# A change to a kernel

A Trainium2 kernel in Tile for eight cores. Each change is traced through the code before it is run; then its result is given, and at the end why.

## The inputs

From the reference program:

~~~python
D_MODEL = 1024
BATCH = 1
SEQ = 256
DEPTH = 2
HEAD_DIM = 64
MLA_HEADS = 4
MLA_Q_LORA = 256
MLA_KV_LORA = 128
MLA_NOPE = 64
MLA_ROPE = 32
MLA_V = 64
DIL_HEADS = 6
DIL_PATTERNS = ((128, 1), (512, 4), (2048, 16))
NSA_HEADS = 6
NSA_KV_GROUPS = 2
NSA_CMP_BLOCK = 32
NSA_CMP_STRIDE = 16
NSA_CMP_HIDDEN = 256
NSA_SEL_BLOCK = 64
NSA_TOP_N = 16
NSA_WINDOW = 512
Q_BLOCK = 128
MIX_WIDTH = (MLA_HEADS + DIL_HEADS + NSA_HEADS) * HEAD_DIM
D_FF = ((8 * D_MODEL // 3 + 255) // 256) * 256
ROPE_THETA = 10000.0
LN_EPS = 1e-5
RMS_EPS = 1e-6
NEG_INF = -1e30
FORCE_SCORE = 1e4
IN_SPLITS = (
    MLA_Q_LORA, MLA_KV_LORA, MLA_ROPE,
    DIL_HEADS * HEAD_DIM, DIL_HEADS * HEAD_DIM, DIL_HEADS * HEAD_DIM,
    NSA_HEADS * HEAD_DIM,
) + (NSA_KV_GROUPS * HEAD_DIM,) * 6 + (NSA_HEADS * 3,)
IN_WIDTH = sum(IN_SPLITS)
kernel_name = 'hybrid_mla_dilated_nsa_macaron_deepnorm'
_drawn_inputs = setup_float32
def setup_float32(seed: int = 0) -> dict:
    key = jax.random.key(0)
    k = jax.random.split(key, 14)
    beta = (8 * DEPTH) ** -0.25
    def nrm(kk, shape, scale):
        return jax.random.normal(kk, shape, jnp.float32) * scale
    return {
        'x': nrm(k[0], (BATCH, SEQ, D_MODEL), 1.0),
        'ffn_w_in': nrm(k[1], (DEPTH, 2, D_MODEL, 2 * D_FF), D_MODEL ** -0.5),
        'ffn_w_out': nrm(k[2], (DEPTH, 2, D_FF, D_MODEL), beta * D_FF ** -0.5),
        'ln_gain': 1.0 + nrm(k[3], (DEPTH, 3, D_MODEL), 0.02),
        'ln_bias': nrm(k[4], (DEPTH, 3, D_MODEL), 0.02),
        'w_in': nrm(k[5], (DEPTH, D_MODEL, IN_WIDTH), D_MODEL ** -0.5),
        'w_out': nrm(k[6], (DEPTH, MIX_WIDTH, D_MODEL), beta * MIX_WIDTH ** -0.5),
        'mla_q_norm': 1.0 + nrm(k[7], (DEPTH, MLA_Q_LORA), 0.02),
        'mla_kv_norm': 1.0 + nrm(k[8], (DEPTH, MLA_KV_LORA), 0.02),
        'mla_w_uq': nrm(k[9], (DEPTH, MLA_Q_LORA, MLA_HEADS * (MLA_NOPE + MLA_ROPE)), MLA_Q_LORA ** -0.5),
        'mla_w_ukv': nrm(k[10], (DEPTH, MLA_KV_LORA, MLA_HEADS * (MLA_NOPE + MLA_V)), MLA_KV_LORA ** -0.5),
        'nsa_cmp_pos': nrm(k[11], (DEPTH, 2, NSA_CMP_BLOCK, HEAD_DIM), 0.1),
        'nsa_cmp_w1': nrm(k[12], (DEPTH, 2, NSA_CMP_BLOCK * HEAD_DIM, NSA_CMP_HIDDEN),
                          (NSA_CMP_BLOCK * HEAD_DIM) ** -0.5),
        'nsa_cmp_w2': nrm(k[13], (DEPTH, 2, NSA_CMP_HIDDEN, HEAD_DIM), NSA_CMP_HIDDEN ** -0.5),
    }
def setup_float32(seed=0):
    import zlib
    import numpy as np
    out = dict(_drawn_inputs(seed))
    spreads = {}
    factors = {'mla_q_norm': 8.0, 'mla_kv_norm': 8.0, 'nsa_cmp_pos': 7.023}
    for name, (base, spread) in spreads.items():
        noise = np.random.default_rng([zlib.crc32(name.encode()), seed]).standard_normal(out[name].shape)
        drawn = base * np.exp(spread * noise) if base else spread * noise
        out[name] = __import__('jax').numpy.asarray(drawn.astype(out[name].dtype))
    for name, factor in factors.items():
        out[name] = (out[name] * factor).astype(out[name].dtype)
    return out
def setup_inputs():
    return {k: jnp.asarray(v).astype(jnp.bfloat16) for k, v in setup_float32(0).items()}
~~~

## The kernel

This version passes the check below. Parts that the changes do not touch are left out, as marked.

~~~python
import numpy as np
import ml_dtypes
import concourse.bass as bass
from concourse import mybir
BF = mybir.dt.bfloat16
F32 = mybir.dt.float32
H = mybir.dt.float16
ACT = mybir.ActivationFunctionType
OP = mybir.AluOpType
AX = mybir.AxisListType
ENG = mybir.EngineType
NC = 8
S = 256
D = 1024
T = 32
U = 16
HID = 352
MT = ((0, 128), (128, 128), (256, 96))
NEG = -1e30
ALPHA = 4.0 ** 0.25
GROUPS = [list(range(NC))]
SET_LN = "natural_log_exp_and_others"
SET_TANH = "exp_and_others"
def input_shard_spec():
    return {
        "ffn_w_out": (None, None, ("core_a", "core_b", "hbm"), None),
        "nsa_cmp_w1": (None, "hbm", None, ("core_a", "core_b")),
        "nsa_cmp_pos": (None, "hbm", None, None),
    }
def _const_tables():
    r64 = np.zeros((128, 128), np.float32)
    r32 = np.zeros((128, 128), np.float32)
    for m in range(128):
        d = m % 64
        if d < 32:
            r64[m + 32, m] = -1.0
        else:
            r64[m - 32, m] = 1.0
        d = m % 32
        if d < 16:
            r32[m + 16, m] = -1.0
        else:
            r32[m - 16, m] = 1.0
    sel = np.zeros((128, 128), np.float32)
# ... lines 45 to 88 left out
def kernel(tc, ins, outs):
    with (
        tc.sbuf_pool(name="wts", bufs=1) as wp,
        tc.sbuf_pool(name="fw", bufs=2) as fwp,
        tc.sbuf_pool(name="act", bufs=2) as ap_,
        tc.sbuf_pool(name="one", bufs=1) as one,
        tc.sbuf_pool(name="pk", bufs=3) as pk,
        tc.psum_pool(name="ps", bufs=7) as pp,
        tc.psum_pool(name="pw", bufs=1) as pw,
        tc.manual_schedule(),
    ):
        _body(tc, ins, outs, wp, fwp, ap_, one, pk, pp, pw)
def _body(tc, ins, outs, wp, fwp, ap_, one, pk, pp, pw):
# ... lines 102 to 112 left out
    def after(later, earlier):
        tc.add_manual_dep(
            later.ins,
            earlier.ins.name,
            mybir.DependencyInfo(mybir.DependencyClass.Sync, mybir.DependencyReason.DATA),
            reason="bulk load behind an exchange",
        )
    def ps(dt=F32, w=512):
        return pp.tile([128, w], dt, name="ps", tag="ps")
    nc.scalar.preload_act_table_set(SET_TANH)
    ident_t = wp.tile([128, 128], BF, name="ident")
    dma(out=ident_t[:], in_=ident_d[:, :])
    ident = ident_t[:]
    xn = wp.tile([128, 2, D], BF, name="xn")
    dma(out=xn[:], in_=x_d.rearrange("(a p) f -> p a f", p=128))
    def load_ffn(l, f, first=False):
        wi = fwp.tile([128, 8, 704], BF, name="wi")
        wo = fwp.tile([128, 3, D], BF, name="wo")
        src = ins["ffn_w_in"][l, f]
        insts = []
        n = 4 if first else 2
        q = 8 // n
        for h in range(n):
# ... lines 136 to 148 left out
    W = {}
    G = {}
    W[0, 0], _ = load_ffn(0, 0, True)
    xo_n = wp.tile([32, D], BF, name="xo_n")
    dma(out=xo_n[:], in_=x_d[bass.ds(pid * T, T), :])
    ftab = wp.tile([128, 4 * T + 16], F32, name="ftab")
    btab = wp.tile([128, 544], BF, name="btab")
    ct = wp.tile([128, 4, 128], BF, name="ct")
    rows = wp.tile([102, 128], BF, name="rows")
# ... lines 158 to 161 left out
    posr = wp.tile([32, 128], BF, name="posr")
# ... lines 163 to 171 left out
    def load_attn(l):
# ... lines 173 to 175 left out
        def ld(nm, c0, c1, n=2):
            t = wp.tile([128, 8, c1 - c0], BF, name=nm)
            q = 8 // n
            for h in range(n):
                insts.append(
                    dma(
                        out=t[:, q * h : q * h + q, :],
                        in_=wl[h * q * 128 : (h + 1) * q * 128, c0:c1].rearrange("(k p) f -> p k f", p=128),
                    )
                )
            a[nm] = t
        ld("wC", 1952, 2738, 4)
        ld("wB", 800, 1568, 4)
        ld("wD", 416, 800)
        ld("wE", 1568, 1952)
        ld("wA", 0, 416)
        a["w1"] = wp.tile([128, 16, 64], BF, name="w1")
        insts.append(dma(out=a["w1"][:], in_=ins["nsa_cmp_w1"][l, 0].rearrange("(j p) f -> p j f", p=128)))
        a["uk"] = wp.tile([128, 512], BF, name="uk")
        insts.append(dma(out=a["uk"][:], in_=ins["mla_w_ukv"][l]))
        a["uq"] = wp.tile([128, 2, 384], BF, name="uq")
        insts.append(dma(out=a["uq"][:], in_=ins["mla_w_uq"][l].rearrange("(k p) f -> p k f", p=128)))
        a["w2"] = wp.tile([64, 2, 4, 64], BF, name="w2")
        for v in range(2):
            insts.append(dma(out=a["w2"][:, v, :, :], in_=ins["nsa_cmp_w2"][l, v].rearrange("(q p) f -> p q f", p=64)))
        a["wo"] = wp.tile([128, 8, D], BF, name="awo")
# ... lines 202 to 211 left out
    eps_ln = wp.tile([128, 1], F32, name="eps_ln")
    eps_rms = wp.tile([128, 1], F32, name="eps_rms")
    nc.gpsimd.memset(eps_ln[:], 1e-5)
    nc.gpsimd.memset(eps_rms[:], 1e-6)
    ones = wp.tile([128, 4, 128], BF, name="ones")
# ... lines 217 to 219 left out
    identh = wp.tile([128, 128], H, name="identh")
    nc.vector.tensor_copy(identh[:], ident)
    qident = wp.tile([128, 128], BF, name="qident")
    nc.vector.tensor_scalar(qident[:], ident, 0.25, None, op0=OP.mult)
    xT = [ap_.tile([128, 8, 8, U], H, name=f"xT{h}") for h in range(2)]
    def x_chunk(kq):
        p_ = ps(BF, 1024)
        for c in range(2):
            for a in range(2):
                nc.tensor.transpose(
                    p_[:, c * 256 + a * 128 : c * 256 + a * 128 + 128],
                    xn[:, a, (2 * kq + c) * 128 : (2 * kq + c + 1) * 128],
                    ident,
                )
        src = p_[:, 0:512].rearrange("p (c r h t) -> p h r c t", c=2, h=2, t=U)
        nc.vector.tensor_copy(xT[0][:, :, 2 * kq : 2 * kq + 2, :], src[:, 0])
        nc.scalar.copy(xT[1][:, :, 2 * kq : 2 * kq + 2, :], src[:, 1])
    warm_t = wp.tile([128, 512], BF, name="warm")
    nc.gpsimd.memset(warm_t[:], 0.0)
    w_ = pw.tile([128, 512], F32, name="warm_ps")
    def warm(n):
        for _ in range(n):
            mm(w_[:], lhsT=warm_t[:, 0:128], rhs=warm_t[:], start=True, stop=True, skip_group_check=True)
    warm(14)
    class Exchange:
        def __init__(self, *dsts):
            self.dsts = dsts
            self.guard = tc.collective(replica_groups=GROUPS, shared_outs=list(dsts), sems=len(dsts))
            self.inc = {}
        def __enter__(self):
            self.cc = self.guard.__enter__()
            return self
        def __exit__(self, *exc):
            return self.guard.__exit__(*exc)
        def send(self, i, src, pattern="R p f -> S p R f", kind="repeat"):
            self.inc[i] = self.cc.remote_dma_broadcast_einops(
                self.dsts[i], src, remote_sem=self.cc.sems[i], **{kind: pattern}
            )
        def wait(self, i):
            self.cc.wait_inc(self.cc.sems[i], self.inc[i], acquire=[self.dsts[i]])
    def ffn(W_, xT, xo, l, j, mode, first=None, mid=None):
# ... lines 261 to 264 left out
        def f1(h, m, ks):
            if (h, m) not in f:
                if first:
                    b = f[1 - h, m][0] if (1 - h, m) in f else ps()
                    f[h, m] = (b, 256 * h)
                else:
                    f[h, m] = (ps(), 0)
            b, o = f[h, m]
# ... lines 273 to 283 left out
        def silu(h, m):
            n = MT[m][1]
            b, o = f[h, m]
            g, u = b[:n, o : o + 128], b[:n, o + 128 : o + 256]
            th = ap_.tile([128, 128], F32, name="th")
            nc.scalar.activation(th[:n, :], g, ACT.Tanh, scale=0.5)
            sg = ap_.tile([128, 128], F32, name="sg")
            nc.vector.scalar_tensor_tensor(sg[:n, :], th[:n, :], 1.0, g, op0=OP.add, op1=OP.mult)
            hid[h, m] = ap_.tile([128, 128], H, name=f"h{h}{m}")
            ev = nc.vector.tensor_tensor(hid[h, m][:n, :], sg[:n, :], u, op=OP.mult)
            if (h, m) == (0, 2):
                hid["ev"] = ev
# ... lines 296 to 310 left out
        def f2_send(h):
            snd = ap_.tile([128, 8, 8, U], H, name=f"snd{h}")
            for i in range(2):
                src = y[h][i][:].rearrange("p (c r t) -> p r c t", c=4, t=U)
                dst = snd[:, :, 4 * i : 4 * i + 4, :]
                ev = (nc.scalar.copy if i else nc.vector.tensor_copy)(dst, src)
            ex.send(h, snd[:].rearrange("p r c t -> p r (c t)"), "R p S f -> S p R f", "rearrange")
            fev.append(ev)
        def summed(r):
            z = ps()
            for i in range(8):
                mm(z[:, 0:128], lhsT=qident[:], rhs=r[:, i, :], start=(i == 0), stop=(i == 7))
            return z[:, 0:128].rearrange("p (c t) -> p c t", t=U)
        if mode == "attn":
            xhl = ap_.tile([128, 8, 2, T], H, name="xhl")
            xb, xl = xhl[:, :, 0, :], xhl[:, :, 1, :]
            hv = lambda t, h: t[:, :, h * U : (h + 1) * U]
        else:
            xb = ap_.tile([128, 2, 8, U], H, name="xb")
            xl = None
            hv = lambda t, h: t[:, h]
        rcv = [ap_.tile([128, 8, 8 * U], H, name=f"rcv{h}") for h in range(2)]
        views = [t[:] for t in rcv]
        if mode == "gather":
            dst = [ap_.tile([128, 8, 8, U], H, name=f"xT{h}") for h in range(2)]
            views += [t[:].rearrange("p r c t -> p r (c t)") for t in dst]
        elif mode == "out":
            dst = [wp.tile([128, 8, D], BF, name=f"oa{h}", tag="awo" if h else "wC") for h in range(2)]
            views += [t[:U] for t in dst]
        new = None if first else ap_.tile([128, 2, 8, U], F32, name="xo")
        with Exchange(*views) as ex:
            def send_x(h):
                if mode == "gather":
                    ex.send(2 + h, xb[:, h].rearrange("p c t -> p (c t)"))
                elif mode == "out":
                    ex.send(2 + h, finish_out(xb, h)[:])
            gens = [
                ln_stages(
                    (lambda h=h: summed(rcv[h])), xo, new, hv(xb, h), h, l, j, hv(xl, h) if xl is not None else None
                )
                for h in range(2)
            ]
            if first:
# ... lines 354 to 373 left out
                ex.wait(1)
                warm(2)
                z = ps()
                for h in range(2):
                    for i in range(8):
                        mm(z[:, h * 128 : h * 128 + 128], lhsT=qident[:], rhs=rcv[h][:, i, :], start=(i == 0), stop=(i == 7))
                v = lambda t: t.rearrange("p c (h t) -> p h c t", h=2)
                gen = ln_full(z, xo_box[0], v(xb), l, j, v(xl))
                next(gen)
                warm(5)
                next(gen)
                new = next(gen)
            else:
                for m in range(3):
                    f1(0, m, range(8))
# ... lines 389 to 403 left out
                next(gens[0])
                warm(2)
                next(gens[0])
                warm(1)
                next(gens[1])
                warm(2)
                next(gens[0])
                if mode == "gather":
                    send_x(0)
                next(gens[1])
                if mode != "out":
                    warm(3 if mode == "gather" else 6)
                    if mode == "attn":
                        next(gens[0])
                else:
                    send_x(0)
                next(gens[1])
# ... lines 421 to 430 left out
        if mode == "out":
            for h in range(2):
                dma(out=out[0].rearrange("(r h t) f -> h t r f", h=2, t=U)[h], in_=dst[h][:U])
            return
        return new, xhl if mode == "attn" else None, dst if mode == "gather" else None, [hid["ev"]] + fev
    lnev = []
    def ln_full(z, xo, xb, l, j, want_lo=None):
        def hct(ap):
            return ap.rearrange("p (h c t) -> p h c t", h=2, t=U)
        zf = ap_.tile([128, 256], F32, name="zf")
        zz = ap_.tile([128, 4, 8, U], BF, name="zz")
# ... lines 442 to 457 left out
        def bc(ap):
            return ap.rearrange("p (h t) -> p h t", t=U).unsqueeze(2).broadcast_to([128, 2, 8, U])
        msq = ap_.tile([128, T], F32, name="msq")
        var = ap_.tile([128, T], F32, name="var")
        rstd = ap_.tile([128, T], F32, name="rstd")
        xc = ap_.tile([128, 2, 8, U], F32, name="xc")
# ... lines 464 to 473 left out
        nc.vector.tensor_tensor(xc[:], xc[:], bc(rstd[:]), op=OP.mult)
        lnev.append(nc.vector.tensor_tensor(xb, xc[:], bb, op=OP.add))
        yield
        xo_n = ap_.tile([128, 2, 8, U], F32, name="xo")
        nc.vector.tensor_tensor(xo_n[:], xc[:], bb, op=OP.add)
        if want_lo is not None:
            nc.vector.tensor_tensor(want_lo, xo_n[:], xb, op=OP.subtract)
        yield xo_n
    def ln_stages(z, xo, xo_n, xb, h, l, j, want_lo=None):
        zf = ap_.tile([128, 8, U], F32, name=f"zf{h}")
        zz = ap_.tile([128, 8, 2, U], BF, name=f"zz{h}")
# ... lines 485 to 497 left out
        msq = ap_.tile([128, U], F32, name=f"msq{h}")
        var = ap_.tile([128, U], F32, name=f"var{h}")
        rstd = ap_.tile([128, U], F32, name=f"rstd{h}")
        nc.scalar.activation(msq[:], st[:, 0:U], ACT.Square)
        xc = ap_.tile([128, 8, U], F32, name=f"xc{h}")
# ... lines 503 to 506 left out
        nc.scalar.activation(rstd[:], var[:], ACT.Exp, scale=-0.5)
        i = (l * 3 + j) * 8
        gb = gains[:, i : i + 8].unsqueeze(2).broadcast_to([128, 8, U])
        bb = gains[:, 48 + i : 56 + i].unsqueeze(2).broadcast_to([128, 8, U])
        nc.vector.tensor_tensor(xc[:], xc[:], gb, op=OP.mult)
        yield
        nc.vector.tensor_tensor(xc[:], xc[:], rstd[:].unsqueeze(1).broadcast_to([128, 8, U]), op=OP.mult)
        lnev.append(nc.vector.tensor_tensor(xb, xc[:], bb, op=OP.add))
        yield
        nc.vector.tensor_tensor(xo_n[:, h], xc[:], bb, op=OP.add)
        if want_lo is not None:
            nc.vector.tensor_tensor(want_lo, xo_n[:, h], xb, op=OP.subtract)
        yield
    def ln_mid(z, xo, l, j):
        xb = ap_.tile([128, 2, 8, U], H, name="xb")
        dst = [ap_.tile([128, 8, 8, U], H, name=f"xT{h}") for h in range(2)]
        with Exchange(*[t[:].rearrange("p r c t -> p r (c t)") for t in dst]) as ex:
            gen = ln_full(z, xo, xb[:], l, j)
            next(gen)
            next(gen)
            for h in range(2):
                ex.send(h, xb[:, h].rearrange("p c t -> p (c t)"))
            nc.scalar.preload_act_table_set(SET_TANH)
            warm(12)
            xo = next(gen)
            ex.wait(0)
            ex.wait(1)
        return xo, dst
    def finish_out(xb, h):
        on = wp.tile([U, D], BF, name=f"on{h}", tag="wE" if h else "wD")
        for q in range(2):
            op_ = ps(H, 1024)
            for c in range(4):
                nc.tensor.transpose(op_[:U, c * 128 : (c + 1) * 128], xb[:, h, 4 * q + c, :], identh[:])
            (nc.scalar.copy if q else nc.vector.tensor_copy)(on[:, 512 * q : 512 * q + 512], op_[:U, 0:512])
        return on
    def proj(dst, wt, c0, x_, n=128):
        for k in range(8):
            mm(dst, lhsT=wt[:, k, c0 : c0 + n], rhs=x_[:, k, :], start=(k == 0), stop=(k == 7), skip_group_check=True)
    def proj2(dst, wt, c0, x_, n=128):
        for k in range(8):
            mm(
                dst.rearrange("p (a t) -> p a t", t=T),
                lhsT=wt[:, k, c0 : c0 + n],
                rhs=x_[:, k],
                start=(k == 0),
                stop=(k == 7),
                skip_group_check=True,
            )
    def attention(l, a, xhl, evs):
        wA, wB, wC, wD, wE = (a[n] for n in ("wA", "wB", "wC", "wD", "wE"))
        def sl(b, i, n=1):
            return b[:, i * T : (i + n) * T]
        def s2(ap):
            return ap
        TB = one.tile([128, 8, T], H, name="TB")
        KB = one.tile([128, 5, 8, T], H, name="KB")
        VB = one.tile([128, 5, 8, T], H, name="VB")
        LB = one.tile([128, 4, 8, T], H, name="LB")
        CB = one.tile([64, 8, 32], H, name="CB")
        with Exchange(TB[:], KB[:], VB[:], LB[:], CB[:]) as ex:
            return attention_body(l, a, xhl, evs, wA, wB, wC, wD, wE, sl, s2, TB, KB, VB, LB, CB, ex)
    def attention_body(l, a, xhl, evs, wA, wB, wC, wD, wE, sl, s2, TB, KB, VB, LB, CB, ex):
        cst = {}
        xb = xhl[:, :, 0, :]
        kb_ = ps()
        proj(s2(sl(kb_, 3)), wC, 256, xb)
        proj(s2(sl(kb_, 4)), wC, 512, xb)
        for i in range(3):
            proj(s2(sl(kb_, i)), wB, i * 128, xb)
        n = 5 * T
        kbs = pk.tile([128, 7 * T], H, name="kbs")
        nc.scalar.copy(kbs[:, :n], kb_[:, :n])
        t1 = pk.tile([128, 7 * T], F32, name="t1")
        t2 = pk.tile([128, 7 * T], F32, name="t2")
        nc.vector.tensor_tensor(t1[:, :n], kb_[:, :n], cosT[:, T : 6 * T], op=OP.mult)
        b0 = ps()
        proj(s2(sl(b0, 0)), wC, 0, xb)
        proj(s2(sl(b0, 1)), wC, 128, xb)
        rp = ps()
        mm(rp[:, :n], lhsT=r64, rhs=kbs[:, :n], start=True, stop=True, skip_group_check=True)
        g0 = one.tile([128, 8, T], H, name="g0")
        nc.scalar.copy(
            g0[:].rearrange("p (q v) t -> p v q t", v=2),
            b0[:, 0 : 2 * T].rearrange("p (v t) -> p v t", v=2).unsqueeze(2).broadcast_to([128, 2, 4, T]),
        )
        g1 = one.tile([128, 5 * T], H, name="g1")
        nc.vector.tensor_tensor(t2[:, :n], rp[:, :n], sinT[:, T : 6 * T], op=OP.mult)
        evs.append(nc.vector.tensor_tensor(g1[:], t1[:, :n], t2[:, :n], op=OP.add))
        ex.send(1, g1[:].rearrange("p (c t) -> p c t", t=T), "R p c t -> S p c R t")
        ex.send(0, g0[:], "R p S f -> S p R f", "rearrange")
        sq = pk.tile([128, 3 * T], H, name="sq")
        kph = pk.tile([32, 3, T], H, name="kph")
        rs = pk.tile([128, 2 * T], F32, name="rs")
        g2 = one.tile([128, 4 * T], H, name="g2")
        u1 = pk.tile([128, T], F32, name="u1")
        u2 = pk.tile([128, T], F32, name="u2")
        cn = pk.tile([128, 3, T], F32, name="cn")
        def lat_kr():
            lat = cst["lat"] = ps()
            proj2(lat[:, 0 : 2 * T], wA, 256, xhl)
            kr = cst["kr"] = ps()
            proj2(kr[0:32, 0 : 2 * T], wA, 384, xhl, 32)
        def lat_kr_c():
            lat, kr = cst["lat"], cst["kr"]
            nc.scalar.copy(cn[:, 0, :], lat[:, T : 2 * T])
            nc.vector.tensor_copy(kph[:, 0:2, :], kr[0:32, 0 : 2 * T].rearrange("p (a t) -> p a t", t=T))
            nc.vector.tensor_tensor(cn[:, 0, :], lat[:, 0:T], cn[:, 0, :], op=OP.add)
            nc.vector.tensor_tensor(kph[:, 2, :], kr[0:32, 0:T], kph[:, 0, :], op=OP.subtract)
            nc.scalar.activation(sq[:, 0:T], cn[:, 0, :], ACT.Square)
        def lat_mid():
            lat, kr = cst["lat"], cst["kr"]
            mm(lat[:, 2 * T : 3 * T], lhsT=o128, rhs=sq[:, 0:T], start=True, stop=True, skip_group_check=True)
            for j, r_ in ((2, sel), (3, rr)):
                for i in range(3):
                    mm(
                        kr[:, j * T : (j + 1) * T],
                        lhsT=r_[0:32, :],
                        rhs=kph[:, i, :],
                        start=(i == 0),
                        stop=(i == 2),
                        skip_group_check=True,
                    )
        def lat_tail():
            lat, kr = cst["lat"], cst["kr"]
            nc.scalar.activation(rs[:, 0:T], lat[:, 2 * T : 3 * T], ACT.Ln, bias=eps_rms[:])
            nc.scalar.activation(rs[:, 0:T], rs[:, 0:T], ACT.Exp, scale=-0.5)
            nc.vector.tensor_tensor(u1[:], kr[:, 2 * T : 3 * T], cosT[:, 0:T], op=OP.mult)
            nc.vector.tensor_tensor(u2[:], kr[:, 3 * T : 4 * T], sinT[:, 0:T], op=OP.mult)
            nc.vector.scalar_tensor_tensor(
                cn[:, 0, :], cn[:, 0, :], gains[:, 100 + l : 101 + l], rs[:, 0:T], op0=OP.mult, op1=OP.mult
            )
            nc.vector.tensor_tensor(u1[:], u1[:], u2[:], op=OP.add)
            nc.vector.tensor_copy(g2[:, 0:T], cn[:, 0, :])
            nc.vector.tensor_copy(g2[:, 2 * T : 3 * T], u1[:])
            nc.vector.tensor_tensor(g2[:, T : 2 * T], cn[:, 0, :], g2[:, 0:T], op=OP.subtract)
            evs.append(nc.vector.tensor_tensor(g2[:, 3 * T : 4 * T], u1[:], g2[:, 2 * T : 3 * T], op=OP.subtract))
            ex.send(3, g2[:].rearrange("p (c t) -> p c t", t=T), "R p c t -> S p c R t")
        qb = ps()
        qraw = pk.tile([128, 7 * T], H, name="qraw")
        qr = pk.tile([128, 7 * T], H, name="qr")
        qt1 = pk.tile([128, 7 * T], F32, name="t1")
        qt2 = pk.tile([128, 7 * T], F32, name="t2")
        dil, nsa = slice(T, 4 * T), slice(4 * T, 7 * T)
        def rope_in(w, b):
            nc.scalar.copy(qraw[:, w], b[:, w])
            nc.vector.tensor_tensor(qt1[:, w], b[:, w], cosQ[:, w], op=OP.mult)
        def rope_out(w):
            qrp = ps()
            mm(qrp[:, w], lhsT=r64, rhs=qraw[:, w], start=True, stop=True, skip_group_check=True)
            nc.vector.tensor_tensor(qt2[:, w], qrp[:, w], sinQ[:, w], op=OP.mult)
            nc.vector.tensor_tensor(qr[:, w], qt1[:, w], qt2[:, w], op=OP.add)
        for i in range(3):
            proj(s2(sl(qb, 1 + i)), wD, i * 128, xb)
        rope_in(dil, qb)
        if l:
            lat_kr()
        b1 = ps()
        proj(s2(sl(b1, 3)), wC, 384, xb)
        proj(s2(sl(b1, 4)), wC, 640, xb)
        rope_out(dil)
        if l:
            lat_kr_c()
            proj(s2(sl(b1, 0)), wB, 384, xb)
            lat_mid()
        for i in range(1 if l else 0, 3):
            proj(s2(sl(b1, i)), wB, 384 + i * 128, xb)
        g3 = one.tile([128, 5 * T], H, name="g3")
        nc.scalar.copy(g3[:], b1[:, 0 : 5 * T])
        ex.send(2, g3[:].rearrange("p (c t) -> p c t", t=T), "R p c t -> S p c R t")
        def nq_proj():
            qb2 = cst["qb2"] = ps()
            for i in range(3):
                for k in range(8):
                    for g in range(2):
                        mm(
                            s2(qb2[64 * g : 64 * g + 64, (4 + i) * T : (5 + i) * T]),
                            lhsT=wE[:, k, g * 192 + i * 64 : g * 192 + i * 64 + 64],
                            rhs=xb[:, k, :],
                            start=(k == 0),
                            stop=(k == 7),
                            tile_position=(0, 64 * g),
                            skip_group_check=True,
                        )
        def nsa_in():
            rope_in(nsa, cst["qb2"])
        if l == 0:
            nq_proj()
            nsa_in()
            warm(2)
            rope_out(nsa)
        else:
            lat_tail()
            warm(1)
        ex.wait(1)
        def nsa_rope():
            rope_out(nsa)
        def gate_proj():
            gp = cst["gp"] = ps()
            for k in range(8):
                for j in range(3):
                    mm(
                        gp[32 * j : 32 * j + 32, 0:6].rearrange("p (g b) -> p g b", g=2),
                        lhsT=xb[:, k, :],
                        rhs=wC[:, k, 768:786].rearrange("p (g j b) -> p j g b", g=2, j=3)[:, j],
                        start=(k == 0),
                        stop=(k == 7),
                        tile_position=(0, 32 * j),
                        skip_group_check=True,
                    )
        def qlat_proj():
            latq = cst["latq"] = ps()
            proj2(latq[:, 0 : 2 * T], wA, 0, xhl)
            proj2(latq[:, 2 * T : 4 * T], wA, 128, xhl)
        def qlat_sq():
            latq = cst["latq"]
            lq = latq[:, 0 : 4 * T].rearrange("p (i a t) -> p i a t", i=2, t=T)
            nc.scalar.copy(cn[:, 1:3, :], lq[:, :, 1, :])
            nc.vector.tensor_tensor(cn[:, 1:3, :], lq[:, :, 0, :], cn[:, 1:3, :], op=OP.add)
            nc.scalar.activation(sq[:, T : 3 * T].rearrange("p (i t) -> p i t", t=T), cn[:, 1:3, :], ACT.Square)
        def qlat_mid():
            latq = cst["latq"]
            for i in range(2):
                mm(
                    latq[:, 4 * T : 5 * T],
                    lhsT=o256,
                    rhs=sq[:, (1 + i) * T : (2 + i) * T],
                    start=(i == 0),
                    stop=(i == 1),
                    skip_group_check=True,
                )
        def qlat_rs():
            latq = cst["latq"]
            nc.scalar.activation(rs[:, T : 2 * T], latq[:, 4 * T : 5 * T], ACT.Ln, bias=eps_rms[:])
            nc.scalar.activation(rs[:, T : 2 * T], rs[:, T : 2 * T], ACT.Exp, scale=-0.5)
        T2 = one.tile([128, 2, S], H, name="T2")
        def raw2():
            ex.wait(0)
            for g in range(2):
                tb = TB[64 * g : 64 * g + 64].rearrange("p r t -> p (r t)")
                nc.vector.tensor_copy(T2[0:64, g, :], tb)
                nc.gpsimd.tensor_copy(T2[64:128, g, 0 : S - 1], tb[:, 1:S])
        Vn = one.tile([128, 2, 5, 128], H, name="Vn")
        def vnat(h):
            tp = ps(H, 1024)
            for v in range(5):
                nc.tensor.transpose(
                    tp[:, v * 128 : (v + 1) * 128],
                    VB[:, v, 4 * h : 4 * h + 4, :].rearrange("p r t -> p (r t)"),
                    identh[:],
                )
            src = tp[:, 0:640].rearrange("p (v d) -> p v d", v=5)
            nc.scalar.copy(Vn[:, h, 0:3, :], src[:, 0:3])
            nc.vector.tensor_copy(Vn[:, h, 3:5, :], src[:, 3:5])
        def vnat0():
            ex.wait(2)
            vnat(0)
        def vnat1():
            vnat(1)
        def zero_o():
            cst["oT"] = ps()
            mm(
                cst["oT"][:, 0 : 8 * T],
                lhsT=zeros,
                rhs=KB[:, 0].rearrange("p r t -> p (r t)"),
                start=True,
                stop=False,
                skip_group_check=True,
            )
        cqh = pk.tile([128, 2, T], H, name="cqh")
        cql = pk.tile([128, 2, T], H, name="cql")
        gate = pk.tile([96, 6], F32, name="gate")
        kl = pk.tile([128, T], H, name="kl")
        qnh = pk.tile([128, 2, T], H, name="qnh")
        qnl = pk.tile([128, 2, T], H, name="qnl")
        qpl = pk.tile([128, T], H, name="qpl")
        uq = a["uq"]
        def q_latent():
            for i in range(2):
                nc.vector.scalar_tensor_tensor(
                    cn[:, 1 + i, :],
                    cn[:, 1 + i, :],
                    gains[:, 96 + 2 * l + i : 97 + 2 * l + i],
                    rs[:, T : 2 * T],
                    op0=OP.mult,
                    op1=OP.mult,
                )
            nc.vector.tensor_copy(cqh[:], cn[:, 1:3, :])
            nc.vector.tensor_tensor(cql[:], cn[:, 1:3, :], cqh[:], op=OP.subtract)
        def q_up():
            mq = cst["mq"] = ps()
            for k in range(2):
                for j, c_ in enumerate((cqh, cql)):
                    for h in range(4):
                        mm(
                            mq[32 * h : 32 * h + 32, 0:T],
                            lhsT=uq[:, k, h * 96 + 64 : h * 96 + 96],
                            rhs=c_[:, k, :],
                            start=(k + j == 0),
                            stop=(k + j == 2),
                            tile_position=(0, 32 * h),
                            skip_group_check=True,
                        )
            for i in range(2):
                for k in range(2):
                    for j, c_ in enumerate((cqh, cql)):
                        for e in range(2):
                            mm(
                                mq[64 * e : 64 * e + 64, (2 + i) * T : (3 + i) * T],
                                lhsT=uq[:, k, (2 * i + e) * 96 : (2 * i + e) * 96 + 64],
                                rhs=c_[:, k, :],
                                start=(k + j == 0),
                                stop=(k + j == 2),
                                tile_position=(0, 64 * e),
                                skip_group_check=True,
                            )
        def gate_exp():
            nc.vector.tensor_scalar(gate[:], cst["gp"][:96, 0:6], -1.0, 80.0, op0=OP.mult, op1=OP.min)
            nc.scalar.activation(gate[:], gate[:], ACT.Exp)
        def gates():
            nc.vector.tensor_scalar(gate[:], gate[:], 1.0, None, op0=OP.add)
            nc.vector.reciprocal(gate[:], gate[:])
        def q_copy():
            mq = cst["mq"]
            nc.scalar.copy(qraw[:, 0:T], mq[:, 0:T])
            nc.scalar.copy(qnh[:], mq[:, 2 * T : 4 * T].rearrange("p (i t) -> p i t", t=T))
        def q_rot():
            mq = cst["mq"]
            nc.vector.tensor_tensor(kl[:], mq[:, 0:T], qraw[:, 0:T], op=OP.subtract)
            nc.vector.tensor_tensor(
                qnl[:], mq[:, 2 * T : 4 * T].rearrange("p (i t) -> p i t", t=T), qnh[:], op=OP.subtract
            )
            nc.vector.tensor_tensor(qt1[:, 0:T], mq[:, 0:T], cosT[:, 0:T], op=OP.mult)
        def q_rot2():
            mq = cst["mq"]
            mm(mq[:, T : 2 * T], lhsT=r32, rhs=qraw[:, 0:T], start=True, stop=False, skip_group_check=True)
            mm(mq[:, T : 2 * T], lhsT=r32, rhs=kl[:], start=False, stop=True, skip_group_check=True)
        def q_tail():
            mq = cst["mq"]
            nc.vector.tensor_tensor(qt2[:, 0:T], mq[:, T : 2 * T], sinT[:, 0:T], op=OP.mult)
            nc.vector.tensor_tensor(qt1[:, 0:T], qt1[:, 0:T], qt2[:, 0:T], op=OP.add)
            nc.vector.tensor_copy(qr[:, 0:T], qt1[:, 0:T])
            nc.vector.tensor_tensor(qpl[:], qt1[:, 0:T], qr[:, 0:T], op=OP.subtract)
        hz = pk.tile([64, 30], F32, name="hz")
        ht = pk.tile([64, 30], F32, name="ht")
        hsl = pk.tile([64, 32], H, name="hsl")
        nc.gpsimd.memset(hsl[:], 0.0)
        def pos_bias():
            pb = ps()
            for j in range(16):
                mm(pb[0:64, 0:1], lhsT=a["w1"][:, j, :], rhs=posT[:, l, j : j + 1], start=(j == 0), stop=(j == 15))
            cst["posb"] = pk.tile([64, 1], F32, name="posb")
            nc.vector.tensor_copy(cst["posb"][:], pb[0:64, 0:1])
        def compress():
            cps = cst["cps"] = ps()
            for j in range(16):
                mm(
                    cps[0:64, 0:30].rearrange("p (g w) -> p g w", g=2),
                    lhsT=a["w1"][:, j, :],
                    rhs=T2[:, :, 2 * j : 2 * j + 16 * 14 + 1 : 16],
                    start=(j == 0),
                    stop=(j == 15),
                    skip_group_check=True,
                )
        def compress2():
            cps = cst["cps"]
            posb = cst["posb"]
            nc.vector.tensor_scalar(hz[:], cps[0:64, 0:30], posb[:], None, op0=OP.add)
            nc.vector.tensor_scalar(ht[:], hz[:], -1.0, 80.0, op0=OP.mult, op1=OP.min)
            nc.scalar.activation(ht[:], ht[:], ACT.Exp)
        def compress_tail():
            nc.vector.tensor_scalar(ht[:], ht[:], 1.0, None, op0=OP.add)
            nc.vector.reciprocal(ht[:], ht[:])
            evs.append(nc.vector.tensor_tensor(hsl[:, 0:30], ht[:], hz[:], op=OP.mult))
            ex.send(4, hsl[:])
        KNh = one.tile([128, 2, S], H, name="KNh")
        KNl = one.tile([128, 2, S], H, name="KNl")
        Vmh = one.tile([128, 2, S], H, name="Vmh")
# ... lines 885 to 901 left out
        def mla_kh():
            kp = cst["kp"]
            for i in range(2):
                nc.scalar.copy(KNh[:, i, :], kp[:, i * S : (i + 1) * S])
        def mla_kl():
            for i in range(2):
                nc.vector.tensor_tensor(KNl[:, i, :], cst["kp"][:, i * S : (i + 1) * S], KNh[:, i, :], op=OP.subtract)
# ... lines 909 to 921 left out
        def mla_vc():
            vp = cst["vp"]
            nc.scalar.copy(Vmh[:, 0, :], vp[:, 0:S])
            nc.vector.tensor_copy(Vmh[:, 1, :], vp[:, S : 2 * S])
        cst["kc"] = pk.tile([128, 32], H, name="kc")
# ... lines 927 to 951 left out
        def cmp_kv2():
# ... lines 953 to 962 left out
            vc = pk.tile([16, 2, 64], H, name="vc")
            nc.vector.tensor_copy(vc[:15], kcp[0:15, 64:192].rearrange("p (g d) -> p g d", g=2))
            cst["vc"] = vc
        def pv(oh, lhsT, rhs, start=False):
            mm(
                cst["oT"][64 * (oh % 2) : 64 * (oh % 2) + 64, (oh // 2) * T : (oh // 2 + 1) * T],
                lhsT=lhsT,
                rhs=rhs,
                start=False,
                stop=False,
                tile_position=(0, 64 * (oh % 2)),
                skip_group_check=True,
            )
        def v3(sp, r0, rn):
            return sp[r0 : r0 + rn, 0:S].rearrange("p (r t) -> p r t", t=T)
        def mask_mm(sp, rows_, m, kk, w=S):
            mm(sp[:rows_, 0:w], lhsT=sel[:kk, :rows_], rhs=m[:kk, :], start=True, stop=False, skip_group_check=True)
        def make(rows_, scores, gcol, vsrc):
            d = {}
            def s_():
                d["sp"] = ps()
                scores(d["sp"])
            def m_():
                d["mx"] = pk.tile([128, 1], F32, name="mx")
                nc.vector.tensor_reduce(d["mx"][:rows_, :], d["sp"][:rows_, 0:S], axis=AX.X, op=OP.max, negate=True)
            def x_():
                d["E"] = pk.tile([128, S], H, name="E")
                d["ll"] = pk.tile([128, 1], F32, name="ll")
                nc.scalar.activation(
                    d["E"][:rows_, :],
                    d["sp"][:rows_, 0:S],
                    ACT.Exp,
                    bias=d["mx"][:rows_, :],
                    accum_out=d["ll"][:rows_, :],
                )
            def r_():
                nc.vector.reciprocal(d["ll"][:rows_, :], d["ll"][:rows_, :])
            def g_():
                d["dg"] = pk.tile([128, 128], H, name="dg")
                if gcol is None:
                    nc.gpsimd.tensor_scalar(
                        d["dg"][:rows_, :rows_], identh[:rows_, :rows_], d["ll"][:rows_, :], None, op0=OP.mult
                    )
                else:
                    nc.gpsimd.tensor_scalar(
                        d["dg"][:rows_, :rows_],
# ... lines 1009 to 1014 left out
            def t_():
                d["tp"] = ps()
                for h in range(2):
                    mm(
                        d["tp"][:, h * 128 : h * 128 + rows_],
                        lhsT=d["E"][:rows_, h * 128 : (h + 1) * 128],
                        rhs=d["dg"][:rows_, :rows_],
                        start=True,
                        stop=True,
                        skip_group_check=True,
                    )
            def c_():
                d["PT"] = pk.tile([128, 2, 128], H, name="PT")
                nc.scalar.copy(d["PT"][:, :, :rows_], d["tp"][:, 0:256].rearrange("p (h r) -> p h r", h=2)[:, :, :rows_])
            def v_():
                for h in range(2):
                    for i, (vfn, oh) in enumerate(vsrc):
                        pv(oh, vfn(h), d["PT"][:, h, i * 32 : (i + 1) * 32])
            return dict(S=s_, M=m_, X=x_, R=r_, G=g_, T=t_, C=c_, V=v_)
        packs = []
        for h0, hn in ((0, 4), (4, 2)):
            def sc(sp, h0=h0, hn=hn):
                mask_mm(sp, 32 * hn, mdil, 128)
                for i in range(hn):
                    h = h0 + i
                    p0 = 64 * (h % 2)
                    s = 1 + h // 2
                    mm(
                        v3(sp, 32 * i, 32),
                        lhsT=qr[p0 : p0 + 64, s * T : (s + 1) * T],
                        rhs=KB[p0 : p0 + 64, s - 1],
                        start=False,
                        stop=(i == hn - 1),
                        tile_position=(p0, 32 * i),
                        skip_group_check=True,
                    )
            packs.append(
                make(
                    32 * hn,
                    sc,
                    None,
                    [
                        ((lambda a_, h=h0 + i: Vn[:, a_, h // 2, 64 * (h % 2) : 64 * (h % 2) + 64]), 4 + h0 + i)
                        for i in range(hn)
                    ],
                )
            )
        for br, ks, vs in ((1, 3, 3), (2, 4, 4)):
            for g in range(2):
                def sc(sp, g=g, ks=ks):
                    mask_mm(sp, 96, mcaus, 128)
                    mm(
                        v3(sp, 0, 96),
                        lhsT=qr[64 * g : 64 * g + 64, 4 * T : 7 * T],
                        rhs=KB[64 * g : 64 * g + 64, ks],
                        start=False,
                        stop=True,
                        skip_group_check=True,
                    )
                packs.append(
                    make(
                        96,
                        sc,
                        g * 3 + br,
                        [
                            ((lambda a_, g=g, v=vs: Vn[:, a_, v, 64 * g : 64 * g + 64]), 10 + 3 * g + j)
                            for j in range(3)
                        ],
                    )
                )
        def cmp_pack():
            d = {}
            def s_():
                d["sp"] = ps()
                mask_mm(d["sp"], 96, mcmp, 32, 32)
                mm(
                    d["sp"][0:96, 0:32],
                    lhsT=qraw[:, 4 * T : 7 * T],
                    rhs=cst["kc"][:],
                    start=False,
                    stop=True,
                    skip_group_check=True,
                )
            def m_():
                d["mx"] = pk.tile([96, 2], F32, name="cmx")
                d["E"] = pk.tile([96, 2, 15], F32, name="cE")
                spv = d["sp"][:96, 0:32].rearrange("p (g w) -> p g w", g=2)[:, :, 0:15]
                nc.vector.tensor_reduce(d["mx"][:], spv, axis=AX.X, op=OP.max)
                nc.vector.tensor_tensor(
                    d["E"][:], spv, d["mx"][:].unsqueeze(2).broadcast_to([96, 2, 15]), op=OP.subtract
                )
            def x_():
                nc.scalar.activation(d["E"][:], d["E"][:], ACT.Exp)
            def r_():
                ll = pk.tile([96, 2], F32, name="cll")
                nc.vector.tensor_tensor(
                    d["E"][:], d["E"][:], cmp01[:96].unsqueeze(1).broadcast_to([96, 2, 15]), op=OP.mult
                )
                nc.vector.tensor_reduce(ll[:], d["E"][:], axis=AX.X, op=OP.add)
                nc.vector.tensor_scalar(ll[:], ll[:], 1e-30, None, op0=OP.max)
                nc.vector.reciprocal(ll[:], ll[:])
                d["ll"] = ll
            def g_():
                ll = d["ll"]
                nc.vector.tensor_tensor(ll[:], ll[:], gate[:, 0:6:3], op=OP.mult)
                d["P"] = pk.tile([96, 2, 16], H, name="cP")
                nc.vector.tensor_tensor(
                    d["P"][:, :, 0:15], d["E"][:], ll[:].unsqueeze(2).broadcast_to([96, 2, 15]), op=OP.mult
                )
            def t_():
                d["tp"] = ps(H, 1024)
                for g in range(2):
                    nc.tensor.transpose(d["tp"][0:15, g * 96 : g * 96 + 96], d["P"][:, g, 0:15], identh[:96, :96])
            def c_():
                d["PT"] = pk.tile([16, 192], H, name="cPT")
                nc.vector.tensor_copy(d["PT"][:15, :], d["tp"][0:15, 0:192])
            def v_():
                for g in range(2):
                    for j in range(3):
                        pv(10 + 3 * g + j, cst["vc"][:15, g, :], d["PT"][:15, g * 96 + j * 32 : g * 96 + j * 32 + 32])
            return dict(S=s_, M=m_, X=x_, R=r_, G=g_, T=t_, C=c_, V=v_)
        packs.append(cmp_pack())
        def sc(sp):
            mask_mm(sp, 128, mcaus, 128)
            for q_, k_ in ((qnh, KNh), (qnl, KNh), (qnh, KNl)):
                for h in range(4):
                    p0 = 64 * (h % 2)
                    mm(
                        sp[32 * h : 32 * h + 32, 0:S],
                        lhsT=q_[p0 : p0 + 64, h // 2, :],
                        rhs=k_[p0 : p0 + 64, h // 2, :],
                        start=False,
                        stop=False,
                        tile_position=(p0, 32 * h),
                        skip_group_check=True,
                    )
            for n, (q_, ks) in enumerate(((qr, 2), (qpl, 2), (qr, 3))):
                for h in range(4):
                    mm(
                        v3(sp, 32 * h, 32),
                        lhsT=q_[32 * h : 32 * h + 32, 0:T],
                        rhs=LB[32 * h : 32 * h + 32, ks],
                        start=False,
                        stop=(n == 2 and h == 3),
                        tile_position=(32 * h, 32 * h),
                        skip_group_check=True,
                    )
        packs.append(make(128, sc, None, [((lambda a_, h=h: Vmh[:, a_, h * 64 : (h + 1) * 64]), h) for h in range(4)]))
        if l == 0:
            hooks = {
                0: (gate_proj,),
                1: (gate_exp, raw2),
                2: (gates, lat_kr),
                3: (lat_kr_c, lat_mid, qlat_proj),
                4: (lat_tail, qlat_sq, qlat_mid, vnat0, pos_bias),
                5: (qlat_rs, q_latent, compress, vnat1, zero_o),
                6: (compress2, q_up),
                7: (compress_tail, q_copy, mla_k, q_rot),
                8: (mla_kh, q_rot2, mla_kl, q_tail, mla_v),
                9: (mla_vc,),
                10: (cmp_kv, cmp_kv2),
            }
            order = (0, 1, 2, 3, 4, 5, None, None, None, 7, None, 6)
        else:
            hooks = {
                0: (nq_proj, nsa_in, gate_proj),
                1: (nsa_rope, gate_exp, raw2, qlat_proj, pos_bias),
                2: (qlat_sq, gates, compress, qlat_mid),
                3: (qlat_rs, q_latent, compress2, vnat0, mla_k),
                4: (mla_kh, compress_tail, q_up, mla_kl, vnat1),
                5: (q_copy, zero_o, q_rot),
                6: (q_rot2, q_tail, mla_v, cmp_kv),
                7: (mla_vc, cmp_kv2),
            }
            order = (0, 1, 2, 3, 4, 5, None, 7, 6)
        packs = [None if i is None else packs[i] for i in order]
        n = len(packs)
        ob = one.tile([128, 8, T], H, name="ob")
        def wout(k0, k1):
            (nc.vector.tensor_copy)(ob[:, k0:k1, :], cst["oT"][:, k0 * T : k1 * T].rearrange("p (k t) -> p k t", t=T))
        def wmm(ks, first, last):
            if first:
                cst["yp"] = ps()
            yp = cst["yp"]
            for k in ks:
                for c in range(8):
                    mm(
                        yp[:, 0:256].rearrange("p (h c t) -> p c h t", h=2, t=U)[:, c],
                        lhsT=a["wo"][:, k, c * 128 : (c + 1) * 128],
                        rhs=ob[:, k, :],
                        start=(first and k == ks[0] and c == 0),
                        stop=(last and k == ks[-1]),
                        skip_group_check=True,
                    )
        for s in range(n + 6):
            def at(i, st_):
                if 0 <= i < n and packs[i]:
                    packs[i][st_]()
            at(s, "S")
            at(s - 6, "V")
            at(s - 3, "R")
            at(s - 3, "G")
            at(s - 1, "M")
            at(s - 4, "T")
            if s <= n:
                warm(1)
            at(s - 2, "X")
            at(s - 5, "C")
            for f_ in hooks.get(s, ()):
                f_()
            if s - 6 == n - 2:
                wout(0, 5)
                wmm((0, 1, 2, 3, 4), True, False)
        wout(5, 8)
        wmm((5, 6, 7), False, True)
        return cst["yp"]
    gains = wp.tile([128, 102], F32, name="gains")
    posT = wp.tile([128, 2, 16], BF, name="posT")
    cosT = wp.tile([128, 6 * T], F32, name="cosT")
    sinT = wp.tile([128, 6 * T], F32, name="sinT")
    cosQ = wp.tile([128, 7 * T], F32, name="cosQ")
    sinQ = wp.tile([128, 7 * T], F32, name="sinQ")
    def setup():
        p_ = ps(BF, 1024)
        nc.tensor.transpose(p_[:, 0:102], rows[:], ident[:102, :102])
        nc.tensor.transpose(p_[:, 128:160], posr[:], ident[:32, :32])
        nc.vector.tensor_copy(gains[:], p_[:, 0:102])
        nc.vector.tensor_scalar(gains[:, 96:100], gains[:, 96:100], 96.0 ** -0.5, None, op0=OP.mult)
        nc.vector.tensor_copy(posT[:], p_[:, 128:160].rearrange("p (l j) -> p l j", l=2))
        for dst, dq, off in ((cosT, cosQ, 0), (sinT, sinQ, 2 * T)):
            nc.gpsimd.tensor_copy(dst[:, 0:T], ftab[:, off : off + T])
            src = ftab[:, off + T : off + 2 * T].unsqueeze(1)
            nc.gpsimd.tensor_copy(
                dst[:, T : 6 * T].rearrange("p (s t) -> p s t", t=T), src.broadcast_to([128, 5, T])
            )
            nc.gpsimd.tensor_scalar(
                dq[:, T : 7 * T].rearrange("p (s t) -> p s t", t=T), src.broadcast_to([128, 6, T]), 0.125, None, op0=OP.mult
            )
    xo_box = []
    def own_x():
        p_ = ps(BF, 1024)
        for c in range(8):
            nc.tensor.transpose(p_[:, c * T : (c + 1) * T], xo_n[:, c * 128 : (c + 1) * 128], ident[:T, :T])
        t = ap_.tile([128, 2, 8, U], F32, name="xo")
        nc.vector.tensor_copy(t[:], p_[:, 0 : 8 * T].rearrange("p (c h t) -> p h c t", h=2, t=U))
        xo_box.append(t)
    a0 = G["a0"]
    def mid():
        own_x()
        setup()
    xo, xhl, _, ev = ffn(W[0, 0], xT, None, 0, 0, "attn", x_chunk, mid)
    after(a0[4], ev[0])
    after(a0[6], ev[2])
    W[1, 0], f10 = load_ffn(1, 0)
    evs = []
    zfn = attention(0, A0, xhl, evs)
    after(a0[12], evs[0])
    after(a0[19], evs[1])
    after(a0[21], evs[2])
    A1, a1 = load_attn(1)
    xo, xT = ln_mid(zfn, xo, 0, 1)
    after(a1[0], lnev[-1])
    n0 = len(lnev)
    xo, _, xT, ev = ffn(W[0, 1], xT, xo, 0, 2, "gather")
    after(a1[4], ev[1])
    after(a1[6], ev[2])
    after(a1[8], lnev[n0 + 1])
    W[1, 1], f11 = load_ffn(1, 1)
    xo, xhl, _, ev = ffn(W[1, 0], xT, xo, 1, 0, "attn")
    after(a1[13], ev[1])
    after(a1[14], ev[2])
    evs = []
    zfn = attention(1, A1, xhl, evs)
    after(a1[19], evs[1])
    after(a1[21], evs[2])
    xo, xT = ln_mid(zfn, xo, 1, 1)
    ffn(W[1, 1], xT, xo, 1, 2, "out")
~~~

## The check

Each version is built for the chip and then run in the instruction-level simulator with its race detector on. The run must end, and the outputs must be finite and agree with the reference within bounds. A version can fail by a data race, a semaphore race, a deadlock, NaN or inf, wrong values, a read of memory that it has not written, or a refusal by the build. The simulator fills memory that was never written with NaN and refuses most reads of bytes that still belong to an earlier tile. Tile gives a tile its slot at its first write; tiles of one tag take their slots in the order in which the code first writes them, while other ready work may be reordered; a deadlock over slots is found when the kernel is built. The race detector takes semaphore waits and drains, with what follows from them, as order. Queue order serves between TensorE's matmuls and transposes, except in the row-tile case below; on another engine it does not order a compute instruction's write after an earlier compute instruction's read, whatever the distance. It also counts as data races, when nothing orders them, two engines on one PSUM bank and 32-partition quadrant, reads included; two matmuls from different row tiles of one tiling mode into one bank and quadrant; and two Pool instructions in which different Q7 cores both read or both write the same 16 partitions, the cores being counted from each operand's start partition. A wait on an engine's compute instruction covers its earlier compute instructions. Most reads of SBUF or PSUM bytes last written under another tensor's name are refused, padding included.

## Change 1, to the kernel above

~~~diff
--- before.py
+++ after.py
@@ -664,13 +664,12 @@
         b1 = ps()
         proj(s2(sl(b1, 3)), wC, 384, xb)
         proj(s2(sl(b1, 4)), wC, 640, xb)
-        rope_out(dil)
         if l:
             lat_kr_c()
-            proj(s2(sl(b1, 0)), wB, 384, xb)
+        for i in range(3):
+            proj(s2(sl(b1, i)), wB, 384 + i * 128, xb)
+        if l:
             lat_mid()
-        for i in range(1 if l else 0, 3):
-            proj(s2(sl(b1, i)), wB, 384 + i * 128, xb)
         g3 = one.tile([128, 5 * T], H, name="g3")
         nc.scalar.copy(g3[:], b1[:, 0 : 5 * T])
         ex.send(2, g3[:].rearrange("p (c t) -> p c t", t=T), "R p c t -> S p c R t")
@@ -1187,6 +1186,7 @@
                 7: (mla_vc, cmp_kv2),
             }
             order = (0, 1, 2, 3, 4, 5, None, 7, 6)
+        wm = {} if l == 0 else {}
         packs = [None if i is None else packs[i] for i in order]
         n = len(packs)
         ob = one.tile([128, 8, T], H, name="ob")
@@ -1216,8 +1216,7 @@
             at(s - 3, "G")
             at(s - 1, "M")
             at(s - 4, "T")
-            if s <= n:
-                warm(1)
+            warm(wm.get(s, 0))
             at(s - 2, "X")
             at(s - 5, "C")
             for f_ in hooks.get(s, ()):
~~~

### Trace

1. Hunks in order.
 - Hunk 1a deletes `rope_out(dil)`, whose parts are one `ps()` tile `qrp`, one r64 matmul, a multiply into `qt2` and an add into `qr`, all over columns T:4T = 32:128.
 - Hunk 1b reorders, for l = 1, `lat_kr_c()`, the three `wB` projections into `b1` columns 0:96, and `lat_mid()`. For l = 0 the three projections stay as they were.
 - Hunk 2 adds `wm`, an empty dict for either layer.
 - Hunk 3 replaces `warm(1)` for s <= n by `warm(wm.get(s, 0))`, touching the `warm_ps` bank only.

2. Hunk 3. `wm.get(s, 0)` is 0 on every trip: s = 0, s = 6, and the last, s = n + 5 (n = 12 at l = 0, n = 9 at l = 1). `range(0)` issues nothing. `w_` is read by no printed line; each warm matmul has start and stop and its own `pw` pool. No wait hangs on its result, so only clock warmth is lost. Closed by `for _ in range(n)`.

3. Hunk 1b at l = 0: both `if l:` blocks are skipped. The loop issues `proj(s2(sl(b1, i)), wB, 384 + i * 128, xb)` for i = 0, 1, 2, with weight columns 384:512, 512:640 and 640:768; `wB` is 1568 - 800 = 768 wide, so the last fits. `b1` columns 0:96 join 96:160 from the two `wC` projections, and g3 copies all 160. Complete.

4. Hunk 1b at l = 1: does `lat_mid` still follow its inputs? `lat_kr_c` writes `sq[:, 0:T]`, `kph` and `cn[:, 0]` earlier in the code, and `lat_mid` reads `sq` and `kph`. Its results in `lat` 64:96 and `kr` 64:128 are read by `lat_tail`, which still comes later. The projections into `b1` touch another tile, and live PSUM tiles never share a bank. The reads of `lat` and `kr` by ScalarE and VectorE against the later matmul writes into those tiles carry dependencies Tile tracks. Closed.

5. PSUM slots: the "ps" tag has 7. At l = 1 the tiles before the packs are kb_, b0, rp, qb, lat, kr, b1: seven. The next one, pack 0's `sp`, can take the slot of kb_, whose last readers (the kbs copy and the t1 multiply) are long before it. Dropping `qrp` removes one request, and none of those seven needs a later tile to be drained. At l = 0 the list is kb_, b0, rp, qb, b1, qb2, the NSA qrp. No cycle at this place.

6. The removed block: who else writes `qr`? The tile is `qr = pk.tile([128, 7 * T], H, name="qr")`, columns 0:224. The writers are `nc.vector.tensor_tensor(qr[:, w], qt1[:, w], qt2[:, w], op=OP.add)` inside `rope_out`, and `nc.vector.tensor_copy(qr[:, 0:T], ...)` in `q_tail`. The remaining calls are `rope_out(nsa)` at l = 0 and `nsa_rope` at l = 1, both with w = 128:224. With `q_tail`'s 0:32, columns 32:128 have no writer.

7. Is `rope_out(dil)` put back through a hook? The hook dicts of both layers name gate_proj, raw2 and the rest; none calls it with `dil`. `rope_in(dil, qb)` still fills `qraw` and `qt1` at 32:128, but not `qr`. So the question stays open against the readers.

8. Readers: pack 0 runs `lhsT=qr[p0 : p0 + 64, s * T : (s + 1) * T]` with s = 1 + h // 2. For h = 0 and 1 that is columns 32:64; for h = 2 and 3, 64:96; pack 1 with h = 4 and 5 takes 96:128. Exactly the missing 96 columns. Order starts 0, 1 in both layers, so pack 0's `S` at s = 0 of layer 0 is the first such read. No `if` guards it.

9. What lies there? At l = 0 this is the first `qr` tile of a pool with three slots for the tag, so nothing under that name has written those bytes. Layer 1's `qr` is only the second tile of that tag and gets no `dil` write either. The read is therefore of unwritten memory; the simulator's fill there is NaN, which would otherwise enter the scores `sp` and the softmax.

10. Weighing. The reordering and the lost warm matmuls close. The missing write of `qr[:, 32:128]` is certain on every schedule and is met at layer 0's first dilated score matmul. The expected report is the unwritten read itself, with NaN as its consequence and a less likely label.

Verdict before the run: it reads memory that it has not written, or goes out of bounds (chance of passing: 2 in 100).

### Result

The version read memory that it had not written, or went out of bounds.

~~~text
concourse.bass_interp.WorkerFailure: Worker process crashed during simulation: 1 (exit code 1), 2 (exit code 1), 4 (exit code 1), 6 (exit code 1)
Worker 1 raised RuntimeError: Attempt to read data for sbuf tensor qr_635 (id: 93) accessed memory that's uninitialized
(The other workers' errors are in this exception's `raised`, and on stderr.)
~~~

## Trying a fix

Steps 6, 8 and 9 found it. Worker 1's `qr_635` (id 93) is the `qr` tile, whose columns 32:128 lost their only writer, `rope_out(dil)`, as packs 0 and 1 read them. Workers 1, 2, 4 and 6 crashed; only worker 1's error is printed.

~~~diff
--- before.py
+++ after.py
@@ -665,4 +665,5 @@
         proj(s2(sl(b1, 3)), wC, 384, xb)
         proj(s2(sl(b1, 4)), wC, 640, xb)
+        rope_out(dil)
         if l:
             lat_kr_c()
~~~

The call again writes `qr` columns 32:128 in both layers before the packs read them. It adds one "ps" tile, at l = 1 the eighth after kb_, b0, rp, qb, lat, kr and b1; it takes kb_'s slot, whose readers come earlier in the code, as in the passing version. The new projection order and the missing warm matmuls stay. A second fault behind the first is possible but unlikely, since Tile tracks the remaining dependencies. Chance of passing: 94 in 100.

The patched version passed the check.

The pass confirms that the missing write of `qr[:, 32:128]` was the fault; the patched version was not run on a chip. The patch cures it, taking back one deleted line and so giving up that part of the change. The later `lat_mid()` and the dropped warm matmuls stay, though no run tested either alone. Another place, by the code, is right after `ex.send(2, ...)`, still before the packs.

## Why change 1 failed

The deciding rule, that memory never written may as a rule not be read, comes from the check. Before the change, `rope_out(dil)` stood unguarded ahead of the packs, so both layers wrote the dilated query columns first. A chip would be harmed too: the code would compute dilated scores from whatever bytes lay in those columns (not run).

The trace in hindsight. The verdict before the run was right, and so was the forecast that the patched version would pass. Steps 6 to 8 decided it: the writers of `qr` were listed by column, the hooks searched, and the reads matched to the missing columns. Step 5's count of seven "ps" tiles in attention before the packs holds in both layers, and the verdict did not use it. With the line restored the count is eight in both layers, against seven slots, and the patched version was built and passed.

To carry over. When a change moves or deletes a helper call that fills one column range of a shared tile, list every remaining writer by column and compare with the ranges that the readers still take.
